# A change to a kernel

A Trainium2 kernel in Tile. Each change is traced through the code before it is run; then its result is given, and at the end why.

## The inputs

From the reference program:

~~~python
D_MODEL = 1024
BATCH = 1
SEQ = 512
DEPTH = 1
DEC_BATCH = 8
DEC_SEQ = 4
PAST_LEN = 4096
PAGE_SIZE = 128
N_HEADS = 8
HEAD_DIM = 64
ATT_WIDTH = N_HEADS * HEAD_DIM
CONV_CH = D_MODEL // 2
CONV_WIDTH = 31
FFN_HIDDEN = -(-8 * D_MODEL // (3 * 256)) * 256
PLE_DIM = 256
Q_BLOCK = 128
LN_EPS = 1e-5
SB_BIAS_INIT = -6.0
DEEPNORM_ALPHA = (2.0 * DEPTH) ** 0.25
DEEPNORM_BETA = (8.0 * DEPTH) ** -0.25
IN_SPLITS = (CONV_CH, CONV_CH, ATT_WIDTH, ATT_WIDTH, ATT_WIDTH, D_MODEL, D_MODEL)
IN_COLS = sum(IN_SPLITS)
kernel_name = 'hybrid_conformer_conv_stickbreaking_decoder_step'
_first_inputs = setup_inputs
_narrow_inputs = setup_inputs
~~~

The reference program's inputs, by name, type and shape:

~~~text
x_prompt: float32 [1, 512, 1024]
x_sample: float32 [8, 4, 1024]
p_prompt: float32 [1, 1, 512, 256]
p_sample: float32 [1, 8, 4, 256]
cache_k: float32 [1, 320, 128, 8, 64]
cache_v: float32 [1, 320, 128, 8, 64]
state_conv: float32 [1, 8, 30, 512]
page_table: int32 [8, 32]
w_in: float32 [1, 1024, 4608]
sb_bias: float32 [1, 8]
conv_w: float32 [1, 31, 512]
conv_b: float32 [1, 512]
conv_ln_g: float32 [1, 512]
conv_ln_b: float32 [1, 512]
w_conv_proj: float32 [1, 512, 1024]
w_att_proj: float32 [1, 512, 1024]
w_out: float32 [1, 1024, 1024]
ln1_g: float32 [1, 1024]
ln1_b: float32 [1, 1024]
w_ffn_up: float32 [1, 1024, 5632]
w_ffn_down: float32 [1, 2816, 1024]
w_ple_gate: float32 [1, 1024, 1024]
w_ple: float32 [1, 256, 1024]
ln2_g: float32 [1, 1024]
ln2_b: float32 [1, 1024]
~~~

## The kernel

This version passes the check below. Parts that the changes do not touch are left out, as marked.

~~~python
from contextlib import ExitStack
import numpy as np
import concourse.bass as bass
import concourse.tile as tile
from concourse import mybir
from concourse._compat import with_exitstack
F32 = mybir.dt.float32
F32R = mybir.dt.float32r
I32 = mybir.dt.int32
AF = mybir.ActivationFunctionType
ALU = mybir.AluOpType
PSUM = bass.MemoryType.PSUM
ALPHA = 2.0 ** 0.25
EPS = 1e-5
LNEXP = "natural_log_exp_and_others"
NEG = -1e30
NT = 544
HT = 272
HA = 256
KW = 31
NPG = 32
POOL = 320
NA = 3
EMB = (1, 2)
FA = []
for _c in range(NA):
    FA += [("wp", _w) for _w in range(2) if EMB[_w] == _c] + [("up", 2 * _c), ("up", 2 * _c + 1)]
GN = [("in", 20), ("ga", 8), ("gc", 8), ("ap", 4), ("cp", 4), ("wo", 8), ("wo2", 6),
      ("fa", len(FA)), ("fb", 2 * NA), ("up", 44 - 2 * NA), ("pg", 8), ("dn", 22)]
BASE, NU = {}, 0
for _n, _c in GN:
    BASE[_n] = NU
    NU += _c
SRC = list(range(BASE["wo2"])) + [BASE["wo"] + 5 - _i for _i in range(6)]
SRC += [BASE["wo2"] + _i for _i in range(len(FA))]
SRC += [BASE["wo2"] + FA.index(("up", _i)) for _i in range(2 * NA)]
SRC += [BASE["wo2"] + len(FA) + _i for _i in range(NU - BASE["up"])]
CW, CB, CG, CBB, L1G, L1B, L2G, L2B, SBR, SBH = 0, 124, 128, 132, 136, 144, 152, 160, 168, 169
CV = 177
ID, MK, MN, SEL = 0, 128, 256, 272
CC = 400
class At:
    def __init__(self, t):
        self.t = t
class Weave:
    def __init__(self):
        self.t = self.act = self.dve = self.pool = self.dma = 0.0
        self.ready, self.free, self.read, self.owner = {}, {}, {}, {}
        self.sides = []
    def on(self, *aps):
        return At(max(self.ready.get(a.name, 0.0) for a in aps))
    def op(self, clock, us, out, reads):
        start = max([getattr(self, clock), self.t] + [self.ready.get(a.name, 0.0) for a in reads])
        setattr(self, clock, start + us)
        self.ready[out.name] = max(self.ready.get(out.name, 0.0), start + us + LAT)
    def take(self, tag, tile, bufs=1):
        q = self.owner.setdefault(tag, [])
        q.append(tile.name)
        if len(q) > bufs:
            self.free[tile.name] = self.read.get(q.pop(0), 0.0)
    def bank(self, tag):
        return lambda: not self.owner.get(tag) or self.read.get(self.owner[tag][0], 1e9) <= self.t
    def add(self, gen, prio=0):
        self.sides.append([prio, gen, self.t, None])
        self.sides.sort(key=lambda s: s[0])
    def when(self, at, fn):
        def gen():
            yield at
            more = fn()
            if more is not None:
                yield from more
        self.add(gen(), -1)
    def step(self, s):
        try:
            r = next(s[1])
        except StopIteration:
            self.sides.remove(s)
            return
        s[2], s[3] = self.t, None
        if isinstance(r, At):
# ... lines 81 to 85 left out
    def run(self, main):
        m = [9, main, 0.0, None]
        self.sides.append(m)
        while self.sides:
            for s in self.sides:
                if s[2] <= self.t and (s[3] is None or s[3]()):
                    self.step(s)
                    break
            else:
                nxt = [s[2] for s in self.sides if s[2] > self.t]
                nxt += [x for x in self.read.values() if x > self.t]
                nxt += [x for x in (self.act, self.dve, self.dma - DMA_AHEAD) if x > self.t]
                if not nxt:
                    raise RuntimeError("streams wait for one another")
                self.t = min(nxt) + 1e-6
class Engine:
    def __init__(self, wv, eng, clock):
        self.wv, self.eng, self.clock = wv, eng, clock
        self.table = None
    def __getattr__(self, name):
        fn = getattr(self.eng, name)
        def call(**kw):
# ... lines 108 to 130 left out
            for a in reads:
                if a.space == PSUM:
                    self.wv.read[a.name] = getattr(self.wv, self.clock) + LAT
        return call
@with_exitstack
def step_kernel(ctx: ExitStack, tc: tile.TileContext, xT, pT, kv, state, pt, W, cv, cc, yT, kT, vT, cvo):
    nc = tc.nc
    wv = Weave()
    T = nc.tensor
    V, S, G = Engine(wv, nc.vector, "dve"), Engine(wv, nc.scalar, "act"), Engine(wv, nc.gpsimd, "pool")
    con = ctx.enter_context(tc.tile_pool(name="con", bufs=1))
    big = ctx.enter_context(tc.tile_pool(name="big", bufs=1))
    ps = ctx.enter_context(tc.tile_pool(name="ps", bufs=1, space=PSUM))
    flag = set()
    on = wv.on
    def done(f):
        return lambda: f in flag
    def slot(name, shape=(128, 2, NT), dt=F32):
        return big.tile(list(shape), dt, tag="s", bufs=NSLOT, name=name)
    def tmp(name):
        return big.tile([128, NT], F32, tag="t", bufs=4, name=name)
    def room():
        q = wv.owner.setdefault("g", [])
        return lambda: len(q) < 2 or q[0] in wv.read
    def gps(name="g"):
        t = ps.tile([128, 2, 512], F32, tag="g", bufs=2, name=name)
        wv.take("g", t, 2)
        return t
    def bank(tag):
        t = ps.tile([128, 512], F32, tag=tag, bufs=1, name=tag)
        wv.take(tag, t)
        return t
    def moved(ap):
        n = 4
        for d in ap.shape:
            n *= d
        wv.dma = max(wv.dma, wv.t + 1.5) + n / 0.357e6
    def load(eng, out, in_):
        eng.dma_start(out=out, in_=in_)
        moved(out)
        wv.ready[out.name] = wv.dma + 1.5
    def store(out, in_):
        nc.scalar.dma_start(out=out, in_=in_)
        moved(in_)
        wv.act = max(wv.act, wv.t) + 0.06
    def mm(us, out, lhsT, rhs, start, stop):
        T.matmul(out, lhsT=lhsT, rhs=rhs, start=start, stop=stop)
        wv.t = max(wv.t, wv.ready.get(lhsT.name, 0.0), wv.ready.get(rhs.name, 0.0), wv.free.get(out.name, 0.0)) + us
        wv.ready[out.name] = wv.t + 0.2
    def tr(out, in_):
        T.transpose(out, in_, ident)
        wv.t = max(wv.t, wv.ready.get(in_.name, 0.0), wv.free.get(out.name, 0.0)) + 0.11
        wv.ready[out.name] = wv.t + 0.2
    def halves(x):
        return x.rearrange("p (s c) -> p s c", s=2)
    def size(ap):
        n = 1
        for d in ap.shape[1:]:
            n *= d
        return n
    def end(clock, us, *aps):
        return max([wv.t, getattr(wv, clock)] + [wv.ready.get(a.name, 0.0) for a in aps]) + us
    def tt(out, in0, in1, op):
        n = size(out)
        e = G if end("pool", (2 * n + 100) / 960, in0, in1) + GBIAS < end("dve", (n + 66) / 960, in0, in1) else V
        e.tensor_tensor(out=out, in0=in0, in1=in1, op=op)
    def split(hi, lo, src, *then):
        n = size(src)
        near = src.space != PSUM
        if near and end("dve", (n / 2 + 66) / 960, src) + VBIAS < end("act", (n + 112) / 1200, src):
            V.tensor_copy(out=hi, in_=src)
        else:
            S.activation(out=hi, in_=src, func=AF.Copy)
        def low():
            (tt if near else V.tensor_tensor)(out=lo, in0=src, in1=hi.bitcast(F32), op=ALU.subtract)
            flag.update(then)
        if not then:
            low()
        else:
            wv.when(on(hi), low)
    def sigmoid(out, in_, t, t2, then, more=None):
        r = tmp("r")[:, :t.shape[1]]
        S.activation(out=t2, in_=in_, func=AF.Abs)
        r2 = halves(r) if len(in_.shape) == 3 else r
        n = size(in_)
        if end("dve", (n + 66) / 960, in_) + VBIAS < end("act", (n + 112) / 1200, in_):
            V.tensor_scalar(out=r2, in0=in_, scalar1=-1.0, scalar2=0.0, op0=ALU.mult, op1=ALU.max)
        else:
            S.activation(out=r2, in_=in_, func=AF.Relu, scale=-1.0)
        S.activation(out=t, in_=t, func=AF.Exp, scale=-1.0)
        S.activation(out=t, in_=t, func=AF.Ln, bias=1.0)
        def last():
            S.activation(out=out, in_=t, func=AF.Exp, scale=-1.0)
            flag.add(then)
            if more is not None:
                wv.when(on(out), more)
        def mid():
            tt(out=t, in0=r, in1=t, op=ALU.add)
            wv.when(on(t), last)
        wv.when(on(t), mid)
    cvt = con.tile([128, CV], F32, name="cvt")
    cct = con.tile([128, CC], F32, name="cct")
    ptt = con.tile([1, 8 * NPG], I32, name="ptt")
    on_m = con.tile([128, 128], F32, name="on_m")
    qblk = con.tile([128, 8, 4, 32], F32, name="qblk")
    ks = con.tile([128, 4, 32], F32, name="ks")
    o_s = con.tile([128, 4, 2, 16], F32, name="o_s")
    sga_s = con.tile([128, 8, 32], F32, name="sga_s")
    cg_s = con.tile([128, 8, 32], F32, name="cg_s")
    anew = con.tile([128, 2, 128], F32, name="anew")
    cnew = con.tile([128, 2], F32, name="cnew")
    eps = con.tile([128, 1], F32, name="eps")
    ident = cct[:, ID:ID + 128]
    raw, hl, kept = {}, {}, {}
    cur = {"pos": 0, "next": 0, "raw": 0, "w": 0, "kv": 0}
    def held(u):
        return "s" if HOLD <= u < NU - 2 else "w"
    def w_load(u):
        if u in SLOTTED:
            raw[u] = slot("wq", (128, 1024))
        else:
            raw[u] = big.tile([128, 1024], F32, tag="wr", bufs=3, name="wr")
            cur["raw"] += 1
        load(nc.sync, raw[u], W[SRC[u]])
    def w_split(u):
        kind = held(u)
        if kind == "s":
            h, lo = slot("wh", (128, 1024), dt=F32R), slot("wl", (128, 1024), dt=F32R)
        else:
            h = big.tile([128, 1024], F32R, tag="wh", bufs=2, name="wh")
            lo = big.tile([128, 1024], F32R, tag="wl", bufs=2, name="wl")
            cur["w"] += 1
        hl[u] = (h, lo)
        if u not in SLOTTED and u not in AGAIN:
            cur["raw"] -= 1
        r = raw.pop(u)
        if u in AGAIN.values():
            kept[u] = r
        split(h, lo, r, ("w", u))
    def loader():
        for u in range(NU):
            if u in FIRST:
                continue
            if u in AGAIN:
                yield lambda: AGAIN[u] in kept
                raw[u] = kept.pop(AGAIN[u])
                continue
            if u in SLOTTED:
                yield lambda: u * 8 <= cur["pos"] + 8 * WAHEAD
            else:
                yield lambda: u * 8 <= cur["pos"] + 32 and cur["raw"] < 3
            w_load(u)
    def splitter():
        for u in range(1, NU):
            yield lambda: u in raw and u * 8 <= cur["pos"] + 15
            if held(u) == "w":
                yield lambda: cur["w"] < 2
            yield on(raw[u])
            w_split(u)
    def weight(pos):
        h, lo = hl[pos // 8]
        i = pos % 8
        return h[:, i * 128:(i + 1) * 128], lo[:, i * 128:(i + 1) * 128]
    def used(pos):
        if pos % 8 == 7:
            u = pos // 8
            if held(u) in cur:
                cur[held(u)] -= 1
            del hl[u]
    FULL = ((0, HT), (HT, NT))
    PROMPT = ((0, 512),)
    def passes(p, cols, k, nk, w, x):
        wh, wl = w
        xh, xl = x
        for a, b, st, sp in ((wh, xh, k == 0, False), (wh, xl, False, False), (wl, xh, False, k == nk - 1)):
            for s, c0, c1 in cols:
                mm((c1 - c0) * 4.25e-4, p[:, s, :c1 - c0], a, b[:, c0:c1], st, sp)
    def products(p, cols, nk, rhs, base, last=True):
        for k in range(nk):
            pos = base + k
            cur["pos"] = max(cur["pos"], pos)
            yield lambda: ("w", pos // 8) in flag and rhs(k) is not None
            w = weight(pos)
            yield on(*w, *rhs(k))
            if k == 0:
# ... lines 316 to 318 left out
            if last:
                used(pos)
            yield
    def gemm(rhs, nk, out, cols=FULL):
        yield room()
        p = gps()
        base = cur["next"]
        cur["next"] += nk
        yield from products(p, [(s, a, b) for s, (a, b) in enumerate(cols)], nk, rhs, base)
        out.append(p)
# ... lines 329 to 376 left out
    def norm_room():
        q = [slot("ln") for i in range(2)]
        f = [t.rearrange("p a c -> p (a c)") for t in q]
        v = [x[:, a:a + 2 * HT] for a in (0, 2 * HT) for x in f]
        return [x.rearrange("p (a c) -> p a c", a=2) for x in v]
    def chain1(zb, l):
        S.activation(out=l, in_=zb, func=AF.Abs)
        S.activation(out=l, in_=l, func=AF.Exp, scale=-1.0)
        S.activation(out=l, in_=l, func=AF.Ln, bias=1.0)
    def scan(l, p, init):
        V.tensor_tensor_scan(out=p[:, ::-1], data0=p[:, ::-1], data1=l[:, ::-1], initial=init,
                             op0=ALU.add, op1=ALU.add)
    def relu(p, zb):
        V.tensor_scalar(out=p, in0=zb, scalar1=0.0, scalar2=None, op0=ALU.max)
    def minus(zb, p):
        V.tensor_tensor(out=zb, in0=zb, in1=p, op=ALU.subtract)
    def chain3(zb):
        S.activation(out=zb, in_=zb, func=AF.Exp)
# ... lines 395 to 400 left out
    NCH = 32
    def prefetch():
        for c in range(NCH):
            r, n = divmod(c, 16)
            reg = {}
            for part in range(2):
                for jj in range(2):
                    yield lambda: cur["kv"] < NKV
                    cur["kv"] += 1
                    t = big.tile([128, 2, 2, 512], F32, tag="kv", bufs=NKV, name="kv")
                    for j in range(2):
                        for g in range(2):
# ... lines 413 to 416 left out
                            load(nc.sync, t[:, j, g, :],
                                 kv[bass.ds(reg[col], 1), :, part * 512:(part + 1) * 512].rearrange("o p c -> (o p) c"))
                    kv_t[c, part, jj] = t
                    del t
        flag.add("kv")
    def d_tiles():
        return (big.tile([128, 256], F32, tag="dz", bufs=2, name="dz"),
                big.tile([128, 256], F32, tag="dl", bufs=2, name="dl"))
    def d_sum():
        return big.tile([128, 256], F32, tag="dp", bufs=1, name="dp")
    z_t = {}
    def scores():
        for c in range(NCH):
# ... lines 430 to 439 left out
            del kv_t[c, 0, 0], kv_t[c, 0, 1]
            cur["kv"] -= 2
            zb, l = d_tiles()
            S.activation(out=zb, in_=z[:, :256], func=AF.Identity, bias=cvt[:, SBR:SBR + 1])
# ... lines 444 to 446 left out
    def decode():
# ... lines 448 to 473 left out
        for r in range(2):
# ... lines 475 to 477 left out
            for n in range(16):
# ... lines 479 to 499 left out
                yield DMARGIN
                yield lambda: (c, 1, 1) in kv_t
                kvs = [kv_t.pop((c, 1, jj)) for jj in range(2)]
                yield on(*kvs)
                for g in range(2):
                    for j in range(4):
                        mm(0.235, av[32 * j:32 * j + 32, :], at[:, g * 128 + 32 * j:g * 128 + 32 * j + 32],
                           kvs[j // 2][:, j % 2, g, :], n == 0 and g == 0, False)
                del kvs, zb, l, at, p
                cur["kv"] -= 2
                yield
            yield lambda: ("vs", r) in v_sb
            for j in range(4):
                mm(0.235, av[32 * j:32 * j + 32, :], anew[:, r, 32 * j:32 * j + 32], v_sb["vs", r], False, True)
            ob = big.tile([128, 512], F32, tag="t", bufs=4, name="ob")
            S.activation(out=ob, in_=av, func=AF.Copy)
            yield on(ob)
            yield wv.bank("tp")
            tp = bank("tp")
            for m in range(4):
                mm(0.11, tp[:, m * 32:m * 32 + 32], ob[:, m * 128:(m + 1) * 128],
                   cct[:, SEL + m * 32:SEL + m * 32 + 32], True, True)
            for hh in range(2):
                V.tensor_copy(out=o_s[64 * hh:64 * hh + 64, :, r, :],
                              in_=tp[64 * hh:64 * hh + 64, :128].rearrange("p (m f c) -> p m f c", m=4, f=2)[:, :, hh, :])
        flag.add("dec")
    pa = {"live": 0, "next": 0}
    def pa_pair(idx, m, tiles):
        rows = [slice(0, 64), slice(64, 128)]
        free = wv.bank("z"), wv.bank("tp")
        yield lambda: free[0]() and free[1]()
        zs = bank("z"), bank("tp")
        seg, n = [], 0
        for i in tiles:
            w = 128 * (i + 1)
            for z, r in zip(zs, rows):
                mm(w * 1.7e-3, z[:, n:n + w], qk[m][r, 0, 128 * i:128 * i + 128], qk[m][r, 1, :w], True, True)
            seg.append((i, n, w))
            n += w
        ab = []
        for hh, z in enumerate(zs):
            h = 2 * m + hh
            a, b = slot("pa", (128, 2, 512)), tmp("pb")
            S.activation(out=a[:, 0, :n], in_=z[:, :n], func=AF.Identity, bias=cvt[:, SBH + h:SBH + h + 1])
            ab.append((a[:, 0], a[:, 1], b))
        del zs, z, a, b
        for zb, l, b in ab:
            yield on(zb)
            for i, c, w in seg:
                d = zb[:, c + w - 128:c + w]
                G.tensor_tensor(out=d, in0=d, in1=cct[:, MK:MK + 128], op=ALU.add)
        for zb, l, b in ab:
            yield on(zb)
            chain1(zb[:, :n], l[:, :n])
        for zb, l, b in ab:
            yield on(l)
            relu(b[:, :n], zb[:, :n])
            for i, c, w in seg:
                scan(l[:, c:c + w], b[:, c:c + w], 0.0)
            minus(zb[:, :n], b[:, :n])
        for zb, l, b in ab:
            yield on(zb)
            chain3(zb[:, :n])
        del b
        ab = [x[:2] for x in ab]
        yield lambda: m in v_sb and pa["next"] == idx
        for zb, l in ab:
            yield on(zb)
            yield PMARGIN
            yield wv.bank("tp")
            tp = bank("tp")
            for c in range(0, n, 128):
                tr(tp[:, c:c + 128], zb[:, c:c + 128])
            S.activation(out=l[:, :n], in_=tp[:, :n], func=AF.Copy)
            del tp
# ... lines 575 to 584 left out
        if tiles[0] == 3:
            t = slot("ohl", (128, 2, 512), dt=F32R)
            split(t[:, 0], t[:, 1], pa["o"], ("oh", m))
            ohl.append((t[:, 0], t[:, 1]))
        pa["live"] -= 1
        pa["next"] += 1
    def prompt_attention():
        idx = 0
# ... lines 593 to 607 left out
    def conv():
        for g in range(2):
            c2 = slot("c")
            for e in range(2):
# ... lines 612 to 615 left out
                a_ = c[:, 0:512]
                b_ = c[:, 512:544].rearrange("p (s q) -> p s q", q=4)
                us_ = u[:, 542:814].rearrange("p (s c) -> p s c", c=34)
                for k in range(KW):
                    w = cvt[:, CW + i * KW + k:CW + i * KW + k + 1]
                    a = u[:, k:k + 512]
                    if k == 0:
                        bb = cvt[:, CB + i:CB + i + 1]
                        V.tensor_scalar(out=a_, in0=a, scalar1=w, scalar2=bb, op0=ALU.mult, op1=ALU.add)
                    else:
                        V.scalar_tensor_tensor(out=a_, in0=a, scalar=w, in1=a_, op0=ALU.mult, op1=ALU.add)
                    if k % 2:
                        yield lambda: wv.dve < wv.t + CAHEAD
                for s in range(0, 8, 4):
                    t = tmp("cs")[:, :16 * KW].rearrange("p (s q k) -> p s q k", q=4, k=KW)
                    for q in range(4):
                        V.tensor_tensor(out=t[:, :, q], in0=us_[:, s:s + 4, q:q + KW],
                                        in1=cvt[:, CW + i * KW:CW + (i + 1) * KW].unsqueeze(1)
                                        .to_broadcast([128, 4, KW]), op=ALU.mult)
                    yield lambda: wv.dve < wv.t + CAHEAD
                    V.tensor_reduce(out=b_[:, s:s + 4], in_=t, op=ALU.add, axis=mybir.AxisListType.X)
                    del t
                V.tensor_scalar(out=b_, in0=b_, scalar1=cvt[:, CB + i:CB + i + 1], scalar2=None, op0=ALU.add)
                yield lambda: wv.dve < wv.t + CAHEAD
                del u, us_, a
                if i == 1:
                    tot = big.tile([128, NT], F32, tag="tot", bufs=1, name="tot")
                    V.tensor_tensor(out=tot, in0=c2[:, 0], in1=c2[:, 1], op=ALU.add)
                elif i > 1:
                    V.tensor_tensor(out=tot, in0=tot, in1=c, op=ALU.add)
            cp.append(c2)
        f = [slot("lnc") for i in range(3)]
        def each(g):
            x = cp[g]
            for e in range(2):
                i = 2 * g + e
                V.tensor_scalar(out=x[:, e], in0=x[:, e], scalar1=cvt[:, CG + i:CG + i + 1],
                                scalar2=cvt[:, CBB + i:CBB + i + 1], op0=ALU.mult, op1=ALU.add)
        yield from norm(cp, 2.0, NT, "o", f, tot, each)
        hs_ = []
        for g in range(2):
            yield on(cp[g])
            for e in range(2):
                t = f[g][:, e]
                sigmoid(t, cp[g][:, e], t, t, ("silu", g, e))
                yield
        for g in range(2):
            x, t = cp[g], f[g]
            for e in range(2):
                yield done(("silu", g, e))
            yield on(t)
            V.tensor_tensor(out=x, in0=x, in1=t, op=ALU.mult)
            h, lo = slot("sh", dt=F32R), slot("sl", dt=F32R)
            yield on(x)
            split(h, lo, x, ("sl", g))
            silu.extend((h[:, e], lo[:, e]) for e in range(2))
        yield done(("sl", 0))
        yield done(("sl", 1))
        cp.clear()
        flag.add("conv")
    def project(nk, lhs, wt, out):
# ... lines 677 to 686 left out
        a = big.tile([128, 256], F32, tag="dz", bufs=2, name="a_s")
# ... lines 688 to 695 left out
    def sample_tail():
        ws, wo = [], []
        yield done("kv")
        def fetch():
            for ww, b, nb in ((ws, "ap", 2), (wo, "wo", 4)):
                for h in range(nb):
                    yield lambda: cur["kv"] < NKV
                    cur["kv"] += 1
                    w = big.tile([128, 2, 1024], F32, tag="kv", bufs=NKV, name="wa")
                    for e in range(2):
                        load(nc.sync, w[:, e, :], W[BASE[b] + 2 * h + e])
                    ww.append(w)
                    del w
# ... lines 709 to 712 left out
        m_s = big.tile([128, 8, 32], F32, tag="dl", bufs=2, name="m_s")
        res = big.tile([128, 8, 32], F32, tag="dl", bufs=2, name="r_s")
# ... lines 715 to 721 left out
        ws.clear()
        cur["kv"] -= 2
        mf = m_s.rearrange("p c q -> p (c q)")
        V.tensor_tensor(out=mf, in0=o[0][:, :256], in1=sga_s.rearrange("p c q -> p (c q)"), op=ALU.mult)
# ... lines 726 to 729 left out
        wo.clear()
        cur["kv"] -= 4
        rs = res.rearrange("p c q -> p (c q)")
        V.tensor_tensor(out=rs, in0=o[0][:, :256], in1=rs, op=ALU.add)
        sq = big.tile([128, 256], F32, tag="dp", bufs=1, name="sq_s")
        yst = big.tile([128, 256], F32, tag="dz", bufs=2, name="y_s")
        y, t = yst[:, :32], yst[:, 32:64]
        def tree(src):
            for n in (128, 64, 32):
                V.tensor_tensor(out=sq[:, :n], in0=src[:, :n], in1=src[:, n:2 * n], op=ALU.add)
                src = sq
        def mean():
            yield on(sq)
            yield wv.bank("av")
            p = bank("av")
            mm(0.06, p[:, :32], on_m, sq[:, :32], True, True)
            ps_.append(p[:, :32])
            yield
# ... lines 748 to 766 left out
        for g in range(4):
            yield lambda: len(x1p) > g
            h, lo = x1p[g]
            split(h[:, :, 512:544], lo[:, :, 512:544], res[:, 2 * g:2 * g + 2], ("x1", 2, g))
    x1, x1p = [], []
    tot1 = []
    def norm1(s, c0, c1, after, tag):
        yield done(after)
        xs = [r[:, :, c0:c1] for r in rr]
        def each(g):
# ... lines 777 to 786 left out
            def low():
                for e in range(2):
                    V.scalar_tensor_tensor(out=lo[:, e, c0:c1], in0=x[:, e], scalar=bs[e],
                                           in1=h[:, e, c0:c1].bitcast(F32), op0=ALU.add, op1=ALU.subtract)
                flag.add(("x1", s, g))
            wv.when(on(h), low)
        yield from norm(xs, 1.0, c1 - c0, tag, norm_room(), tot1[0][:, c0:c1], each, L1G)
    def norms1():
        yield from norm1(0, 0, HA, "woA", "o")
        yield from norm1(1, HA, 512, "woB", "o")
        yield done("rs")
        r_t.clear()
        rr.clear()
# ... lines 800 to 816 left out
    def residual():
        x_hl.clear()
        for g in range(4):
            yield lambda: wv.dve < wv.t + CAHEAD
            h, lo = (t.bitcast(F32) for t in x_tiles[g])
            r = slot("rr")
            V.tensor_tensor(out=r, in0=h, in1=lo, op=ALU.add)
            x_tiles[g] = h = lo = None
            yield lambda: wv.dve < wv.t + CAHEAD
            V.tensor_scalar(out=r, in0=r, scalar1=ALPHA, scalar2=None, op0=ALU.mult)
            rr.append(r)
            r = None
        x_tiles.clear()
        r_t.extend(rr[c // 2][:, c % 2] for c in range(8))
        flag.add("rr")
    def main():
# ... lines 833 to 835 left out
        h0, l0 = (big.tile([128, 1024], F32R, tag=n, bufs=2, name=n) for n in ("wh", "wl"))
        raw[0] = slot("wq", (128, 1024))
        come = {}
        for c in range(8):
            load(nc.sync, xr[c // 2][:, c % 2], xT[c // 2][:, c % 2 * NT:(c % 2 + 1) * NT])
            come[c] = wv.dma + 1.5
            if c < 2:
                h = slice(512 * c, 512 * c + 512)
                load(nc.scalar if c == 0 else nc.sync, raw[0][:, h], W[0][:, h])
                come["w", c] = wv.dma + 1.5
            if c == 2:
# ... lines 847 to 853 left out
        nc.gpsimd.memset(eps, EPS)
        wv.add(first_sample(list(xr), dict(raw)), 2)
        wv.add(prefetch(), 0)
        wv.add(sample_tail(), 4)
        x_tiles.extend((slot("xh", dt=F32R), slot("xl", dt=F32R)) for g in range(4))
        cur["w"] = 1
        hl[0] = (h0, l0)
        def start():
            for c in range(8):
                yield At(come[c])
                h, lo = (t[:, c % 2] for t in x_tiles[c // 2])
                x_hl.append((h, lo))
                split(h, lo, xr[c // 2][:, c % 2])
                if c < 2:
                    h = slice(512 * c, 512 * c + 512)
                    yield At(come["w", c])
                    split(h0[:, h], l0[:, h], raw[0][:, h])
                if c == 1:
                    del raw[0]
                    flag.add(("w", 0))
                    wv.add(loader(), -1)
                    wv.add(splitter(), -1)
            xr.clear()
        wv.add(start(), -1)
        def xin(k):
            return x_hl[k] if k < len(x_hl) else None
        def glu(i, u, p, t):
            yield done(("sg", i))
            yield on(t, p)
            V.tensor_tensor(out=u[:, 30:302], in0=p[:, 0, :HT], in1=t[:, :HT], op=ALU.mult)
            V.tensor_tensor(out=u[:, 302:542], in0=p[:, 1, :240], in1=t[:, HT:512], op=ALU.mult)
            V.tensor_tensor(out=u[:, 542:814].rearrange("p (s c) -> p s c", s=8)[:, :, 30:34],
                            in0=p[:, 1, 240:HT].rearrange("p (s q) -> p s q", q=4),
                            in1=t[:, 512:544].rearrange("p (s q) -> p s q", q=4), op=ALU.mult)
            flag.add(("u", i))
            yield on(u)
            store(cvo[i], u[:, 512:814])
        vs = v2 = None
        wv.add(prompt_attention(), 2)
        wv.add(conv(), 3)
        for w, m in ORDER:
            o = []
            if w in "qk":
                yield from gemm(xin, 8, o, PROMPT)
            else:
                yield from gemm(xin, 8, o)
            p = o.pop()
            if w == "q":
                qk.append(slot("qk"))
                S.activation(out=qk[m][:, 0, 0:512], in_=p[:, 0], func=AF.Copy, scale=0.125)
            elif w == "k":
                S.activation(out=qk[m][:, 1, 0:512], in_=p[:, 0], func=AF.Copy)
                if m == 0:
                    yield done("qs")
                V.tensor_copy(out=qk[m][:, 1, 512:544], in_=ks[:, m])
                wv.when(on(qk[m]), lambda m=m: store(kT[m], qk[m][:, 1]))
                flag.add(("k", m))
            elif w == "b":
                u = slot("u", (128, 814))
                us[m] = u
                nc.gpsimd.memset(u[:, 0:30], 0.0)
                load(nc.sync, u[:, 542:814], state[m])
                sg = tmp("sg")
                sigmoid(sg, p[:, :, :HT], sg, halves(sg), ("sg", m))
            elif w == "a":
                wv.add(glu(m, us[m], p, sg), 0)
                sg = None
            else:
                vt = tmp("vt")
                S.activation(out=halves(vt), in_=p[:, :, :HT], func=AF.Copy)
                wv.when(on(vt), lambda m=m, vt=vt: store(vT[m], vt))
                if m % 2 == 0:
                    v2 = slot("v", (128, 2, 512))
                if m == 0:
                    vs = slot("vs", (128, 2, 512))
                def back(m=m, vt=vt, v2=v2):
                    yield wv.bank("tp")
                    tp = bank("tp")
                    for kt in range(4):
                        tr(tp[:, kt * 128:(kt + 1) * 128], vt[:, kt * 128:kt * 128 + 128])
                    V.tensor_copy(out=v2[:, m % 2], in_=tp)
                    v_sb[m] = v2[:, m % 2]
                    def sample():
                        yield wv.bank("tp")
                        tp = bank("tp")
                        for r in range(2):
                            tr(tp[:, r * 128:(r + 1) * 128], vt[:, 400 + 16 * r:528 + 16 * r])
                        V.tensor_copy(out=vs[:, :, m * 128:(m + 1) * 128],
                                      in_=tp[:, :256].rearrange("p (r c) -> p r c", r=2))
                        if m == 3:
                            v_sb["vs", 0], v_sb["vs", 1] = vs[:, 0], vs[:, 1]
                    wv.when(on(v2), sample)
                wv.when(on(vt), back)
        ga = []
        for c in range(8):
            o = []
            yield from gemm(xin, 8, o)
            if c % 2 == 0:
                ga.append(slot("ga"))
            t = ga[c // 2][:, c % 2]
            sigmoid(t, o[0][:, :, :HT], t, halves(t), ("ga", c))
        gate_c = []
        for c in range(8):
            o = []
            yield from gemm(xin, 8, o)
            if c % 2 == 0:
                gate_c.append(slot("gc"))
            t = gate_c[c // 2][:, c % 2]
            sigmoid(t, o[0][:, :, :HT], t, halves(t), ("gc", c))
        wv.add(residual(), 6)
        yield done("pa")
        for m in range(4):
            yield done(("oh", m))
        for c in range(8):
            o = []
            yield from gemm(lambda k: ohl[k], 4, o, PROMPT)
            yield done(("ga", c))
            t = ga[c // 2][:, c % 2]
            G.tensor_copy(out=sga_s[:, c], in_=t[:, 512:544])
            V.tensor_tensor(out=t[:, 0:512], in0=o[0][:, 0], in1=t[:, 0:512], op=ALU.mult)
        ohl.clear()
        flag.add("ga")
        yield done("conv")
        for c in range(8):
# ... lines 978 to 985 left out
            if c % 2:
                t = gate_c[c // 2]
                h = [slot("m", (128, 2, 2, HA), dt=F32R) for s in range(2)]
                for s in range(2):
                    split(h[s][:, 0], h[s][:, 1], t[:, :, HA * s:HA * s + HA], ("mh", s, c // 2))
                    m_hl[s].extend((h[s][:, 0, e], h[s][:, 1, e]) for e in range(2))
                gate_c[c // 2] = ga[c // 2] = None
        silu.clear()
        yield done("rr")
        tot1.append(big.tile([128, NT], F32, tag="tot", bufs=1, name="tot1"))
        flag.add("m")
        h = t = None
        wv.add(norms1(), NPRIO)
        base = cur["next"]
        cur["next"] += 14 * 8
        for s, (c0, c1) in enumerate(((0, HA), (HA, 512))):
            first = None
# ... lines 1003 to 1020 left out
        h, lo = slot("ph", dt=F32R), slot("pl", dt=F32R)
        split(h, lo, p_raw, "ph")
        ph = [(h[:, e], lo[:, e]) for e in range(2)]
        p_raw = h = lo = None
        pw, pp = [], []
        def embed(n, base):
            for c in range(len(pw), n):
                yield room()
                p = gps()
                yield done("ph")
                yield from products(p, [(s, a, b) for s, (a, b) in enumerate(FULL)], 2, lambda k: ph[k],
                                    base + 8 * FA.index(("wp", c // 4)) + 2 * (c % 4))
                if c % 2 == 0:
                    pp.append(slot("pw"))
                pw.append(pp[c // 2][:, c % 2])
                S.activation(out=halves(pw[c]), in_=p[:, :, :HT], func=AF.Copy)
        for g in range(4):
            yield done(("x1", 0, g))
        def xin1(k):
            return x1[k]
        hs = []
        sp = {"buf": None, "left": 0}
        def h_tile():
            part = []
            for e in range(2):
                if sp["left"] == 0:
                    if NA <= len(hs) < NA + 10:
                        sp["buf"] = big.tile([128, 3, NT], F32R, tag="kv", bufs=NKV, name="h")
                        sp["left"] = 3
                    else:
                        sp["buf"] = slot("h", dt=F32R)
                        sp["left"] = 2
                sp["left"] -= 1
                part.append(sp["buf"][:, sp["left"]])
            hs.append(tuple(part))
        def gate(pg, t):
            S.activation(out=t, in_=pg, func=AF.Sigmoid)
            wv.when(on(t), lambda: V.tensor_tensor(out=t, in0=pg, in1=t, op=ALU.mult))
        def gated(pu, t, t1, hi, lo, then):
            V.tensor_tensor(out=t, in0=pu, in1=t, op=ALU.mult)
            wv.when(on(t), lambda: split(hi, lo, t1, then))
        def late(c, s, p, t, h, lo):
            if s == 0:
                yield done(("fg", c))
            gated(p, t, t, h, lo, ("h", c, s))
        base = cur["next"]
        cur["next"] += 8 * (len(FA) + 2 * NA)
        for s, (c0, c1) in enumerate(((0, HA), (HA, NT))):
            if s:
                ph.clear()
                yield lambda: all(("x1", i, g) in flag for i in (1, 2) for g in range(4))
            for c in range(NA):
                if s == 0:
                    yield from embed(4 * sum(e <= c for e in EMB), base)
                    h_tile()
                n = c1 - c0
                t = tmp("sg")[:, :n]
                for i in range(2):
                    yield room()
                    p = gps()
                    yield from products(p, [(0, c0, c1)], 8, xin1, base + 8 * (len(FA) + 2 * c + i if s else FA.index(("up", 2 * c + i))))
                    if i == 0 and s == 0:
                        sigmoid(t, p[:, 0, :n], t, t, ("fg", c),
                                lambda p=p, t=t: V.tensor_tensor(out=t, in0=p[:, 0, :HA], in1=t, op=ALU.mult))
                    elif i == 0:
                        gate(p[:, 0, :n], t)
                    else:
                        wv.add(late(c, s, p[:, 0, :n], t, hs[c][0][:, c0:c1], hs[c][1][:, c0:c1]), -1)
                    p = None
                t = None
        p = t = None
        for c in range(NA, 22):
            o = []
            yield from gemm(xin1, 8, o)
            t = tmp("sg")
            gate(o[0][:, :, :HT], halves(t))
            o = []
            yield from gemm(xin1, 8, o)
            h_tile()
            gated(o[0][:, :, :HT], halves(t), t, *hs[c], ("h", c, 1))
        ss = []
        for c in range(8):
            o = []
            yield from gemm(xin1, 8, o)
            t = tmp("sg")
            S.activation(out=halves(t), in_=o[0][:, :, :HT], func=AF.Sigmoid)
            d = pw[c]
            xh, xl = x1[c]
            V.scalar_tensor_tensor(out=d, in0=d, scalar=1.0, in1=t, op0=ALU.mult, op1=ALU.mult)
            V.scalar_tensor_tensor(out=d, in0=xh.bitcast(F32), scalar=ALPHA, in1=d, op0=ALU.mult, op1=ALU.add)
            V.scalar_tensor_tensor(out=d, in0=xl.bitcast(F32), scalar=ALPHA, in1=d, op0=ALU.mult, op1=ALU.add)
            ss.append(d)
        x1.clear()
        nc.scalar.preload_act_table_set(LNEXP)
        tot2 = big.tile([128, NT], F32, tag="tot", bufs=1, name="tot2")
        for c in range(22):
            yield done(("h", c, 1))
        for c in range(8 - NLAST):
            o = []
            yield from gemm(lambda k: hs[k], 22, o)
            V.tensor_tensor(out=halves(ss[c]), in0=o[0][:, :, :HT], in1=halves(ss[c]), op=ALU.add)
            if c:
                V.tensor_tensor(out=tot2, in0=ss[0] if c == 1 else tot2, in1=ss[c], op=ALU.add)
        def norm2(s):
            c0 = HT * s
            xs = [r[:, :, c0:c0 + HT] for r in pp]
            def each(g):
                x = xs[g]
                for e in range(2):
                    i = 2 * g + e
                    S.activation(out=x[:, e], in_=x[:, e], func=AF.Identity, scale=cvt[:, L2G + i:L2G + i + 1],
                                 bias=cvt[:, L2B + i:L2B + i + 1])
                    nc.sync.dma_start(out=yT[i][:, c0:c0 + HT], in_=x[:, e])
            yield from norm(xs, 1.0, HT, "oz"[s], norm_room(), tot2[:, c0:c0 + HT], each)
        def evac2(i, s, p):
            x = ss[8 - NLAST + i][:, HT * s:HT * s + HT]
            V.tensor_tensor(out=x, in0=p, in1=x, op=ALU.add)
            tt = tot2[:, HT * s:HT * s + HT]
            V.tensor_tensor(out=tt, in0=tt, in1=x, op=ALU.add)
            if i == NLAST - 1:
                wv.add(norm2(s), 5)
        base = cur["next"]
        pl = [gps() for i in range(NLAST)]
        for s, cs in enumerate(FULL):
            for i in range(NLAST):
                yield from products(pl[i], [(s,) + cs], 22, lambda k: hs[k], base + 22 * i, s == 1)
                evac2(i, s, pl[i][:, s, :HT])
    with tc.manual_schedule():
        wv.run(main())
LAT = 0.2
VBIAS = 2.0
GBIAS = 0.5
DMA_AHEAD = 5.0
CAHEAD = 1.5
WAHEAD = 5
PSTEP = 1.0
PLIVE = 2
NSLOT = 26
NKV = 7
KMARGIN = 1.0
DMARGIN = 0.2
PMARGIN = 0.2
NPRIO = 0
NLAST = 2
HOLD = BASE["dn"] + (8 - NLAST) * 22 // 8
ORDER = [(w, m) for m in range(4) for w in "qkbav"]
FIRST = [ORDER.index((w, m)) for m in range(4) for w in "qk"]
SLOTTED = [*FIRST, *range(BASE["wo"], BASE["wo2"])]
AGAIN = {u: SRC[u] for u in range(BASE["wo2"], BASE["fa"])}
def _units(w):
    kk, cn = w.shape[0] // 128, w.shape[1] // 128
    t = w.reshape(kk, 128, cn, 128).transpose(2, 0, 1, 3).reshape(kk * cn // 8, 8, 128, 128)
    return t.transpose(0, 2, 1, 3).reshape(kk * cn // 8, 128, 1024)
def layout(d):
    d = {k: np.asarray(v) for k, v in d.items()}
# ... lines 1176 to 1178 left out
    pT = p.reshape(1, 2, 128, 544).transpose(0, 2, 1, 3).reshape(1, 128, 1088)
    kv = np.empty((POOL, 128, 1024), np.float32)
    kv[:, :, :512] = d["cache_k"][0].reshape(POOL, 128, 4, 128).transpose(0, 3, 2, 1).reshape(POOL, 128, 512)
    kv[:, :, 512:] = d["cache_v"][0].reshape(POOL, 128, 512)
    st = np.zeros((4, 128, 8, 34), np.float32)
    st[:, :, :, :30] = d["state_conv"][0].transpose(2, 0, 1).reshape(4, 128, 8, 30)
# ... lines 1185 to 1191 left out
    W = [{"q": q, "k": k, "v": v, "a": a, "b": b}[w][m:m + 1] for w, m in ORDER]
    W += [ga_, _units(wi[:, 2560:3584]), ap, _units(d["w_conv_proj"][0])]
    W += [_units(d["w_out"][0])]
    wu = {"up": np.stack([ug, uu], axis=1).reshape(44, 128, 1024), "wp": _units(d["w_ple"][0])}
    W += [wu[n][i:i + 1] for n, i in FA] + [wu["up"][2 * NA:]]
    W += [_units(d["w_ple_gate"][0]), _units(d["w_ffn_down"][0])]
    def cols(v):
        return v.reshape(-1, 128).T
    cv = np.concatenate(
        [d["conv_w"][0].T.reshape(4, 128, KW).transpose(1, 0, 2).reshape(128, 124)]
        + [cols(d[n][0]) for n in ("conv_b", "conv_ln_g", "conv_ln_b", "ln1_g", "ln1_b", "ln2_g", "ln2_b")]
        + [np.tile(np.repeat(d["sb_bias"][0], 4), 4)[:, None], np.tile(d["sb_bias"][0][None], (128, 1))], axis=1)
# ... lines 1204 to 1209 left out
    for m in range(4):
        for hh in range(2):
            for j in range(4):
                for q in range(4):
                    cc[32 * j + 4 * (2 * m + hh) + q, SEL + m * 32 + hh * 16 + j * 4 + q] = 1.0
    return {"xT": xT, "pT": pT, "kv": kv, "state": st.reshape(4, 128, 272),
            "pt": d["page_table"].reshape(1, 256).astype(np.int32), "W": np.concatenate(W), "cv": cv, "cc": cc}
OUTS = {"yT": (8, 128, 544), "kT": (4, 128, 544), "vT": (4, 128, 544), "cvo": (4, 128, 302)}
def unlayout(r):
    def tok(a):
        t = a.reshape(-1, 544).T
        return t[:512], t[512:]
    yp, ys = tok(r["yT"])
    kp, ks = tok(r["kT"])
    vp, vs = tok(r["vT"])
    c = r["cvo"].reshape(512, 302)
    cs = c[:, 30:].reshape(512, 8, 34)[:, :, 4:].transpose(1, 2, 0)
    k = np.ascontiguousarray
    return (k(yp[None]), k(ys.reshape(8, 4, 1024)), k(kp.reshape(1, 1, 512, 8, 64)), k(vp.reshape(1, 1, 512, 8, 64)),
            k(c[:, :30].T[None, None]), k(ks.reshape(1, 8, 4, 8, 64)), k(vs.reshape(1, 8, 4, 8, 64)), k(cs[None]))
def kernel(**inputs):
# ... lines 1231 to 1234 left out
    for name, a in layout(inputs).items():
        a = np.ascontiguousarray(a)
        arrays[f"in_{name}"] = a
        args.append(nc.dram_tensor(f"in_{name}", a.shape, mybir.dt.from_np(a.dtype), kind="ExternalInput").ap())
    for name, shape in OUTS.items():
        args.append(nc.dram_tensor(f"out_{name}", shape, F32, kind="ExternalOutput").ap())
    with tile.TileContext(nc) as tc:
        step_kernel(tc, *args)
    r = _run(nc, [arrays], core_ids=[0])
    return unlayout({n: r.results[0][f"out_{n}"] for n in OUTS})
~~~

## The check

Each version is built for the chip and then run in the instruction-level simulator with its race detector on. The run must end, and the outputs must be finite and agree with the reference within bounds. A version can fail by a data race, a semaphore race, a deadlock, NaN or inf, wrong values, a read of memory that it has not written, or a refusal by the build. The simulator fills memory that was never written with NaN and refuses most reads of bytes that still belong to an earlier tile. Tile gives a tile its slot at its first write; tiles of one tag take their slots in the order in which the code first writes them, while other ready work may be reordered; a deadlock over slots is found when the kernel is built. The race detector takes semaphore waits and drains, with what follows from them, as order. Queue order serves between TensorE's matmuls and transposes, except in the row-tile case below; on another engine it does not order a compute instruction's write after an earlier compute instruction's read, whatever the distance. It also counts as data races, when nothing orders them, two engines on one PSUM bank and 32-partition quadrant, reads included; two matmuls from different row tiles of one tiling mode into one bank and quadrant; and two Pool instructions in which different Q7 cores both read or both write the same 16 partitions, the cores being counted from each operand's start partition. A wait on an engine's compute instruction covers its earlier compute instructions. Most reads of SBUF or PSUM bytes last written under another tensor's name are refused, padding included.

## Change 1, to the kernel above

~~~diff
--- before.py
+++ after.py
@@ -20,7 +20,7 @@
 KW = 31
 NPG = 32
 POOL = 320
-NA = 3
+NA = 4
 EMB = (1, 2)
 FA = []
 for _c in range(NA):
@@ -145,9 +145,14 @@
     on = wv.on
     def done(f):
         return lambda: f in flag
+    def spare(n):
+        return lambda: cur["t"] <= 4 - n
+    def drop():
+        cur["t"] -= 1
     def slot(name, shape=(128, 2, NT), dt=F32):
         return big.tile(list(shape), dt, tag="s", bufs=NSLOT, name=name)
     def tmp(name):
+        cur["t"] += 1
         return big.tile([128, NT], F32, tag="t", bufs=4, name=name)
     def room():
         q = wv.owner.setdefault("g", [])
@@ -226,6 +231,7 @@
                 wv.when(on(out), more)
         def mid():
             tt(out=t, in0=r, in1=t, op=ALU.add)
+            drop()
             wv.when(on(t), last)
         wv.when(on(t), mid)
     cvt = con.tile([128, CV], F32, name="cvt")
@@ -242,7 +248,7 @@
     eps = con.tile([128, 1], F32, name="eps")
     ident = cct[:, ID:ID + 128]
     raw, hl, kept = {}, {}, {}
-    cur = {"pos": 0, "next": 0, "raw": 0, "w": 0, "kv": 0}
+    cur = {"t": 0, "pos": 0, "next": 0, "raw": 0, "w": 0, "kv": 0}
     def held(u):
         return "s" if HOLD <= u < NU - 2 else "w"
     def w_load(u):
@@ -511,7 +517,8 @@
             yield lambda: ("vs", r) in v_sb
             for j in range(4):
                 mm(0.235, av[32 * j:32 * j + 32, :], anew[:, r, 32 * j:32 * j + 32], v_sb["vs", r], False, True)
-            ob = big.tile([128, 512], F32, tag="t", bufs=4, name="ob")
+            yield spare(1)
+            ob = tmp("ob")[:, :512]
             S.activation(out=ob, in_=av, func=AF.Copy)
             yield on(ob)
             yield wv.bank("tp")
@@ -519,6 +526,7 @@
             for m in range(4):
                 mm(0.11, tp[:, m * 32:m * 32 + 32], ob[:, m * 128:(m + 1) * 128],
                    cct[:, SEL + m * 32:SEL + m * 32 + 32], True, True)
+            drop()
             for hh in range(2):
                 V.tensor_copy(out=o_s[64 * hh:64 * hh + 64, :, r, :],
                               in_=tp[64 * hh:64 * hh + 64, :128].rearrange("p (m f c) -> p m f c", m=4, f=2)[:, :, hh, :])
@@ -537,6 +545,7 @@
             seg.append((i, n, w))
             n += w
         ab = []
+        yield spare(2)
         for hh, z in enumerate(zs):
             h = 2 * m + hh
             a, b = slot("pa", (128, 2, 512)), tmp("pb")
@@ -557,6 +566,7 @@
             for i, c, w in seg:
                 scan(l[:, c:c + w], b[:, c:c + w], 0.0)
             minus(zb[:, :n], b[:, :n])
+            drop()
         for zb, l, b in ab:
             yield on(zb)
             chain3(zb[:, :n])
@@ -627,6 +637,7 @@
                     if k % 2:
                         yield lambda: wv.dve < wv.t + CAHEAD
                 for s in range(0, 8, 4):
+                    yield spare(1)
                     t = tmp("cs")[:, :16 * KW].rearrange("p (s q k) -> p s q k", q=4, k=KW)
                     for q in range(4):
                         V.tensor_tensor(out=t[:, :, q], in0=us_[:, s:s + 4, q:q + KW],
@@ -635,6 +646,7 @@
                     yield lambda: wv.dve < wv.t + CAHEAD
                     V.tensor_reduce(out=b_[:, s:s + 4], in_=t, op=ALU.add, axis=mybir.AxisListType.X)
                     del t
+                    drop()
                 V.tensor_scalar(out=b_, in0=b_, scalar1=cvt[:, CB + i:CB + i + 1], scalar2=None, op0=ALU.add)
                 yield lambda: wv.dve < wv.t + CAHEAD
                 del u, us_, a
@@ -657,6 +669,7 @@
             yield on(cp[g])
             for e in range(2):
                 t = f[g][:, e]
+                yield spare(1)
                 sigmoid(t, cp[g][:, e], t, t, ("silu", g, e))
                 yield
         for g in range(2):
@@ -885,6 +898,7 @@
             V.tensor_tensor(out=u[:, 542:814].rearrange("p (s c) -> p s c", s=8)[:, :, 30:34],
                             in0=p[:, 1, 240:HT].rearrange("p (s q) -> p s q", q=4),
                             in1=t[:, 512:544].rearrange("p (s q) -> p s q", q=4), op=ALU.mult)
+            drop()
             flag.add(("u", i))
             yield on(u)
             store(cvo[i], u[:, 512:814])
@@ -913,12 +927,14 @@
                 us[m] = u
                 nc.gpsimd.memset(u[:, 0:30], 0.0)
                 load(nc.sync, u[:, 542:814], state[m])
+                yield spare(2)
                 sg = tmp("sg")
                 sigmoid(sg, p[:, :, :HT], sg, halves(sg), ("sg", m))
             elif w == "a":
                 wv.add(glu(m, us[m], p, sg), 0)
                 sg = None
             else:
+                yield spare(1)
                 vt = tmp("vt")
                 S.activation(out=halves(vt), in_=p[:, :, :HT], func=AF.Copy)
                 wv.when(on(vt), lambda m=m, vt=vt: store(vT[m], vt))
@@ -940,6 +956,7 @@
                             tr(tp[:, r * 128:(r + 1) * 128], vt[:, 400 + 16 * r:528 + 16 * r])
                         V.tensor_copy(out=vs[:, :, m * 128:(m + 1) * 128],
                                       in_=tp[:, :256].rearrange("p (r c) -> p r c", r=2))
+                        drop()
                         if m == 3:
                             v_sb["vs", 0], v_sb["vs", 1] = vs[:, 0], vs[:, 1]
                     wv.when(on(v2), sample)
@@ -951,6 +968,7 @@
             if c % 2 == 0:
                 ga.append(slot("ga"))
             t = ga[c // 2][:, c % 2]
+            yield spare(1)
             sigmoid(t, o[0][:, :, :HT], t, halves(t), ("ga", c))
         gate_c = []
         for c in range(8):
@@ -959,6 +977,7 @@
             if c % 2 == 0:
                 gate_c.append(slot("gc"))
             t = gate_c[c // 2][:, c % 2]
+            yield spare(1)
             sigmoid(t, o[0][:, :, :HT], t, halves(t), ("gc", c))
         wv.add(residual(), 6)
         yield done("pa")
@@ -1058,7 +1077,10 @@
             wv.when(on(t), lambda: V.tensor_tensor(out=t, in0=pg, in1=t, op=ALU.mult))
         def gated(pu, t, t1, hi, lo, then):
             V.tensor_tensor(out=t, in0=pu, in1=t, op=ALU.mult)
-            wv.when(on(t), lambda: split(hi, lo, t1, then))
+            def parts():
+                split(hi, lo, t1, then)
+                drop()
+            wv.when(on(t), parts)
         def late(c, s, p, t, h, lo):
             if s == 0:
                 yield done(("fg", c))
@@ -1074,6 +1096,7 @@
                     yield from embed(4 * sum(e <= c for e in EMB), base)
                     h_tile()
                 n = c1 - c0
+                yield spare(2)
                 t = tmp("sg")[:, :n]
                 for i in range(2):
                     yield room()
@@ -1092,6 +1115,7 @@
         for c in range(NA, 22):
             o = []
             yield from gemm(xin1, 8, o)
+            yield spare(1)
             t = tmp("sg")
             gate(o[0][:, :, :HT], halves(t))
             o = []
@@ -1102,11 +1126,13 @@
         for c in range(8):
             o = []
             yield from gemm(xin1, 8, o)
+            yield spare(1)
             t = tmp("sg")
             S.activation(out=halves(t), in_=o[0][:, :, :HT], func=AF.Sigmoid)
             d = pw[c]
             xh, xl = x1[c]
             V.scalar_tensor_tensor(out=d, in0=d, scalar=1.0, in1=t, op0=ALU.mult, op1=ALU.mult)
+            drop()
             V.scalar_tensor_tensor(out=d, in0=xh.bitcast(F32), scalar=ALPHA, in1=d, op0=ALU.mult, op1=ALU.add)
             V.scalar_tensor_tensor(out=d, in0=xl.bitcast(F32), scalar=ALPHA, in1=d, op0=ALU.mult, op1=ALU.add)
             ss.append(d)
@@ -1149,7 +1175,7 @@
         wv.run(main())
 LAT = 0.2
 VBIAS = 2.0
-GBIAS = 0.5
+GBIAS = 2.0
 DMA_AHEAD = 5.0
 CAHEAD = 1.5
 WAHEAD = 5
~~~

### Trace

1. Hunks in order.
 - `NA = 4`: lengths of `FA`, `GN`, `BASE`, `SRC`, `HOLD`, the host order of `W`, the first FFN loop and `h_tile`.
 - `spare`, `drop`, and the count in `tmp`: a Python counter `cur["t"]` for tag `t` (4 buffers of [128, 544] F32).
 - `sigmoid`: `drop()` after the add that reads `r`.
 - `cur` gains key `"t"`.
 - `decode`: `ob` comes from `tmp`, cut to 512 columns, with `spare(1)` and `drop`.
 - `pa_pair`: `spare(2)` after the score matmuls, and a `drop` per head.
 - `conv`: `spare(1)` and `drop` for `cs`; `spare(1)` before each sigmoid.
 - `glu`, the `b` and `v` arms, `sample`, and the `ga` and `gc` loops: the same pair for `sg`, `vt`, `r`.
 - `gated`, both FFN loops, and the gate loop for `pw`: the same.
 - `GBIAS = 2.0`: choice of Pool or Vector in `tt`.
 No PSUM tag and no hand-written semaphore changes.

2. Unit tables. `FA` becomes up0, up1, wp0, up2, up3, wp1, up4, up5, up6, up7, which is 10 entries. `GN` counts are 20, 8, 8, 4, 4, 8, 6, 10, 8, 36, 8, 22, so `NU` = 142. `BASE["wo2"]` = 52, `BASE["fa"]` = 58, `BASE["up"]` = 76, `BASE["dn"]` = 120. `SRC` has 52 + 6 + 10 + 8 + 66 = 142 entries, and its largest value is 52 + 10 + 65 = 127. On the host, `W` has 52 + 10 + 36 + 8 + 22 = 128 units, through `wu["up"][2 * NA:]`. The index stays in bounds and the two orders agree.

3. Does the loop use the same order? First trip, c=0, s=0: `embed(0)` makes nothing; positions are base + 0 and base + 8 (up0, up1). c=1: wp0 at index 2, then 3 and 4. c=2: wp1 at 5, then 6 and 7. Last, c=3: `embed(8)` finds eight already made; then 8 and 9. With s=1 the index is 10 + 2c + i, ending at 17. `cur["next"]` grows by 8 × 18 = 144, and 58 + 18 = 76 is exactly `BASE["up"]`. The unit `fb` i loads `SRC` 52 + `FA.index(("up", i))`, which is the right weight. `HOLD` = 120 + 16 = 136 moves with `dn`.

4. `h_tile`. Lengths 0 to 3 take one slot each (4 slots, two parts apiece). Lengths 4 to 13 need 20 parts, so seven `kv` tiles of three parts, with one part over; `NKV` is 7. The last 8 pairs need 16 parts: one from that remainder and 15 from 8 slots. Total slots are 12; with NA=3 they were 3 + 9 = 12. A `kv` slot is 8192 bytes and the new tile 3 × 544 × 4 = 6528, so it fits. The first `kv` tile of `h` comes after `("x1", 2, g)`, which `sample_tail` sets after `cur["kv"] -= 4`.

5. Question: does the fourth early `h` overfill tag `s`? Printed holders in the s=0 pass are `rr` 4, `x1p` 8, `ph`/`pl` 2, `pp` 4, `h` 4, which is 22, plus 2 for each `norm_room`: 24 or 26 of 26. The norms run as a separate stream whose progress does not need these products. Lines 800 to 816 and 1003 to 1020 are left out, so a stale holder cannot be excluded. The printed count closes at 26, without a margin.

6. Is every `tmp` matched by a `drop`? `r`: in `mid`, which follows the last read of `r`. `ob`: after the four transposing matmuls, its last reads. `pb`: after `minus`, its last read. `cs`: after the reduce. First-loop `sg`: in `glu`, after three multiplies. `vt`: in `sample`, after both `tr` calls; the store of `vt` was queued by an earlier `when` on the same `vt`. FFN `sg`: in `parts`, after `split`. With `then` set, `split` queues `low`, which still reads `src` after the drop, so this one needs following.

7. In `parts`, `src` is `t1` and `low` runs only at `on(hi)`. The counter therefore reports room slightly early. Could a fifth tile be first written before `low` is issued? That `low` comes from a priority -1 stream as soon as `hi` is modelled ready. In the first loop a new trip holds one `sg` and later one `r`; `spare(2)` demands at most two live before it. After that a whole eight-product group, about 2.6 µs of modelled TensorE time, passes before `r` is taken. In the c ≥ `NA` loop only about one `sg` is live. Three or four is the printed maximum, so the early drop is covered by the spacing rather than by the counter itself.

8. Is the check atomic? `run` evaluates `s[3]()` and calls `step` at once, and the `tmp` calls follow without a yield in `b`, `pa_pair`, `v`, `ga` and `gc`. The exception is the first FFN loop, where `r` follows later; `conv` and `pa` are finished there, so the remaining taker would be `decode`, with one `ob`.

9. Question: can the new waits form a cycle? `pa_pair` takes `z` and `tp`, then waits at `yield spare(2)`. Meanwhile a `vt` waits for `tp` in `back` or `sample`, and `ob` waits for `tp` after being counted. The cycle needs three such undroppable holders. `sg`, `r`, `cs` and `pb` drop without `tp`. Each `vt` is a full `qkbav` round apart. Between them the `b` arm must itself see a count of at most 2, a moment at which the higher-priority `pa_pair` (2 against 9) gets served. The `when` streams have priority -1, so a waiting `vt` wins `tp` over `pa_pair`. Three holders would need three delayed `vt` together when the banks are taken. Three delayed `vt` at once is possible on paper but remote.

10. Does `drop` release the memory early? It changes a Python number only; tiles still carry their own dependencies, so no data race or stale read follows. A count that is too low could only produce an over-full tag. The slice `tmp("ob")[:, :512]` is fully written by the `AF.Copy` activation before the matmuls read it, and `av` is [128, 512].

11. `GBIAS`. `tt` now picks Pool less often. Callers are `mid` (all SBUF), `norm` (all SBUF) and `split` with `near`, so Pool never gets PSUM; the Trainium skill's PSUM page says Pool cannot access it. Vector accepts every such add or subtract. Values do not change, and moving work to Vector removes Pool pairs.

12. Key `"t"` in `cur`: `held` returns `"s"` or `"w"`, so `used` is unaffected. `spare` closes over `cur`, which is assigned before any stream runs.

13. Weighing. Tables, parts and counters agree; no certain fault appears. The riskiest point is a deadlock over tags `s` and `t`, with `pa_pair` waiting while holding `tp`. The `b` arm's `spare(2)` and the stream priorities close it for practical schedules. The forecast is a pass, with a deadlock as the remaining risk.

Verdict before the run: it passes the check (chance of passing: 70 in 100).

### Result

The version passed the check.

## Why change 1 passed

A near version deadlocked:

~~~text
DeadlockException: Deadlock detected!
Tile r_5827 (needed by I-5829, InstTensorScalarPtr from kernel.py::108) is waiting for a slot of tag 't' of pool 'big' (bufs=4); all of that tag's slots are held by r_5781, r_5786, r_5802, r_5822.
Tile wr_5808 (needed by I-5809, InstDMACopy from kernel.py::169) is waiting for a slot of tag 'wr' (without tag= or offset=, a tile's tag is its name) of pool 'big' (bufs=3); all of that tag's slots are held by wr_5321, wr_5437, wr_5593.
If the tiles on a line above must be live at the same time, raise bufs= for their tag or give some of them another tag.
  line 1241, in kernel: with tile.TileContext(nc) as tc:
~~~

From that version to this one (the hunks that bear on the fault; 16 others are left out):

~~~diff
--- before.py
+++ after.py
@@ -146,7 +146,12 @@
     def done(f):
         return lambda: f in flag
+    def spare(n):
+        return lambda: cur["t"] <= 4 - n
+    def drop():
+        cur["t"] -= 1
     def slot(name, shape=(128, 2, NT), dt=F32):
         return big.tile(list(shape), dt, tag="s", bufs=NSLOT, name=name)
     def tmp(name):
+        cur["t"] += 1
         return big.tile([128, NT], F32, tag="t", bufs=4, name=name)
     def room():
@@ -227,4 +232,5 @@
         def mid():
             tt(out=t, in0=r, in1=t, op=ALU.add)
+            drop()
             wv.when(on(t), last)
         wv.when(on(t), mid)
@@ -243,5 +249,5 @@
     ident = cct[:, ID:ID + 128]
     raw, hl, kept = {}, {}, {}
-    cur = {"pos": 0, "next": 0, "raw": 0, "w": 0, "kv": 0}
+    cur = {"t": 0, "pos": 0, "next": 0, "raw": 0, "w": 0, "kv": 0}
     def held(u):
         return "s" if HOLD <= u < NU - 2 else "w"
@@ -658,4 +670,5 @@
             for e in range(2):
                 t = f[g][:, e]
+                yield spare(1)
                 sigmoid(t, cp[g][:, e], t, t, ("silu", g, e))
                 yield
@@ -952,4 +969,5 @@
                 ga.append(slot("ga"))
             t = ga[c // 2][:, c % 2]
+            yield spare(1)
             sigmoid(t, o[0][:, :, :HT], t, halves(t), ("ga", c))
         gate_c = []
@@ -960,4 +978,5 @@
                 gate_c.append(slot("gc"))
             t = gate_c[c // 2][:, c % 2]
+            yield spare(1)
             sigmoid(t, o[0][:, :, :HT], t, halves(t), ("gc", c))
         wv.add(residual(), 6)
@@ -1149,5 +1175,5 @@
         wv.run(main())
 LAT = 0.2
-VBIAS = 1
+VBIAS = 2.0
 GBIAS = 2.0
 DMA_AHEAD = 5.0
~~~

The place most likely to break was tag `t` with its 4 buffers. `sigmoid` writes `r`, but the add that last reads it is emitted later, in `mid`, through `wv.when(on(t), mid)`. Under `tc.manual_schedule()`, if a fifth `r` is written first in the code and every add that could free its slot stands behind it on the same engine, the build finds a cycle.

The near version's message shows this: `r_5827` waits for a slot, and all four are held by `r_5781`, `r_5786`, `r_5802` and `r_5822`. It is needed by an `InstTensorScalarPtr`, which is `sigmoid`'s `V.tensor_scalar`. The stuck `wr` load is likely a consequence. The message does not name the callers; likely they are `conv`'s four sigmoids, separated only by a bare `yield` and, between the two `g`, `yield on(cp[g])`, plus one in `ga` or `gate_c`.

Here `yield spare(1)` before those calls, with `cur["t"] += 1` in `tmp` and `drop()` after the add, holds a fifth `tmp` until a `drop()` has run, which for `r` is after its add is emitted. `VBIAS` 1 against 2.0 can also move which engine takes the relu, and so the order; neither edit was run alone. The starting kernel, without a counter, passed by its emission timing alone.

A build deadlock gives no program, so nothing reaches a chip.

The trace in hindsight. The pass was reached through steps 6 and 8: every `tmp` has a `drop`, and the calls follow `spare` without a yield, save for `r` in the first FFN loop, as step 8 says. The recounts hold: 142 units, 10 entries in `FA`, largest source 127, `HOLD` 136, 12 slots for `h`. Step 13 ranked `pa_pair` holding `tp` as the main risk, while the run next door stuck on five `r` tiles; step 7 asked about a fifth tile only in the FFN loops, and the silu and `ga`/`gc` sigmoids were not tried without the counter. Step 5 rested on left-out lines. Step 9 closed on "remote", a guess. The pass settles tags `s` and `t` for this build order, including the early drop in `parts`.

To carry over. When a tile's last read is emitted from a deferred callback, count how many tiles of its tag can be first written before that callback runs. A change to modelled costs such as `VBIAS` can alter that count unless a counter bounds it.
